# A change to a kernel

A Trainium2 kernel in raw Bass. Each change is traced through the code before it is run; then its result is given, and at the end why.

## The inputs

From the reference program:

~~~python
D_MODEL = 1024
BATCH = 1
SEQ = 512
DEPTH = 1
DEC_BATCH = 8
DEC_SEQ = 1
PAST_LEN = 2048
PAGE_SIZE = 128
HEAD_DIM = 64
D_MIX = D_MODEL
GROUP_W = D_MIX // 4
C_CONV = GROUP_W
H_NSA = GROUP_W // HEAD_DIM
H_MOBA = GROUP_W // HEAD_DIM
C_POOL = GROUP_W
CONV_W = 31
L_CMP = 32
CMP_STRIDE = 16
L_SEL = 64
N_SEL = 16
WINDOW = 512
MOBA_BLOCK = 256
MOBA_TOPK = 3
POOL_WINDOWS = (2, 4, 8, 16)
POOL_GROUPS = len(POOL_WINDOWS)
POOL_GW = C_POOL // POOL_GROUPS
POOL_MAX = max(POOL_WINDOWS)
D_FF = 4 * D_MODEL
ALPHA = (2 * DEPTH) ** 0.25
BETA = (8 * DEPTH) ** -0.25
LN_EPS = 1e-5
Q_CHUNK = 64
WIN_QBLOCK = 128
ATTN_SCALE = HEAD_DIM ** -0.5
N_CONV_IN = 2 * C_CONV
N_NSA_Q = H_NSA * HEAD_DIM
N_NSA_KV = 6 * HEAD_DIM
N_NSA_G = 3 * H_NSA
N_MOBA_IN = 3 * H_MOBA * HEAD_DIM
N_POOL_IN = C_POOL
N_IN = N_CONV_IN + N_NSA_Q + N_NSA_KV + N_NSA_G + N_MOBA_IN + N_POOL_IN
IN_SPLITS = tuple(int(s) for s in np.cumsum([N_CONV_IN, N_NSA_Q, N_NSA_KV, N_NSA_G, N_MOBA_IN]))
~~~

The reference program's inputs, by name, type and shape:

~~~text
x_prompt: float32 [1, 512, 1024]
x_sample: float32 [8, 1, 1024]
cache_moba_kv: float32 [1, 160, 128, 2, 4, 64]
cache_nsa_kv: float32 [1, 160, 128, 4, 64]
state_nsa_win: float32 [1, 8, 512, 2, 64]
state_conv: float32 [1, 8, 30, 256]
state_pool: float32 [1, 8, 15, 256]
page_table: int32 [8, 16]
w_in: float32 [1, 1024, 2188]
conv_dw: float32 [1, 31, 256]
conv_dw_b: float32 [1, 256]
conv_ln_g: float32 [1, 256]
conv_ln_b: float32 [1, 256]
conv_pw: float32 [1, 256, 256]
nsa_cmp_pos: float32 [1, 2, 32, 64]
nsa_cmp_w1: float32 [1, 2, 2048, 64]
nsa_cmp_w2: float32 [1, 2, 64, 64]
pool_w: float32 [1, 4, 64, 64]
pool_scale: float32 [1, 256]
w_out: float32 [1, 1024, 1024]
ln1_g: float32 [1, 1024]
ln1_b: float32 [1, 1024]
w_up: float32 [1, 1024, 4096]
w_down: float32 [1, 4096, 1024]
ln2_g: float32 [1, 1024]
ln2_b: float32 [1, 1024]
~~~

## The kernel

This version passes the check below. Parts that the changes do not touch are left out, as marked.

~~~python
import concourse.bass as bass
from concourse import mybir
from contextlib import ExitStack
import numpy as np
F32 = mybir.dt.float32
F32R = mybir.dt.float32r
BF16 = mybir.dt.bfloat16
I32 = mybir.dt.int32
ALU = mybir.AluOpType
ACT = mybir.ActivationFunctionType
AX = mybir.AxisListType
P = 128
D = 1024
KT = D // P
T, B = 512, 8
NT = T + B
HALF = NT // 2
NX = NT + 2
H, HD = 4, 64
PAGE, PAGES = 128, 16
NPOOL = 160
NCHUNK = 128
NCMP = NCHUNK - 1
NCMP_P = T // 16 - 1
NSELB = 33
CW = 31
ALPHA = 2.0 ** 0.25
EPS = 1e-5
NEG = -1e30
FF = 4 * D
NG = 4
QT = T // P
S_CMP, S_Q, S_KSEL, S_KWIN, S_V, S_GATE, S_CA, S_CG, S_PO, S_MQ, S_MK, S_MV = 0, 1, 3, 4, 5, 6, 7, 9, 11, 13, 15, 17
NSLOT = 19
PANEL_SLOT = [S_CA, S_CG, S_CMP, S_Q, S_Q + 1, S_CA + 1, S_CG + 1, S_PO, S_PO + 1, S_MQ, S_MQ + 1,
              S_KSEL, S_V, S_MK, S_MK + 1, S_MV, S_MV + 1]
NSA_PANEL = 5
N_IN_PANELS = len(PANEL_SLOT)
NGATE, GW = 12, 32
ROW_SLOTS = [(S_GATE, S_KSEL, S_V, S_KWIN), (S_Q, S_Q + 1, S_MQ, S_MQ + 1), (S_MK, S_MK + 1, S_MV, S_MV + 1)]
MIX_SLOT = [S_CA, S_CA + 1, S_Q, S_Q + 1, S_MQ, S_MQ + 1, S_PO, S_PO + 1]
MIX_ORDER = [0, 1, 6, 7, 2, 3, 4, 5]
OUT0 = N_IN_PANELS
FFN = []
# ... lines 45 to 47 left out
N_PANELS = FF0 + len(FFN)
LAST = N_PANELS - KT
AHEAD = [(LAST - 6,), (LAST - 5,), (LAST - 4,), (LAST - 3,), (LAST - 2,), (LAST - 1, LAST, LAST + 1), (LAST + 2, LAST + 3), (LAST + 4, LAST + 5)]
UPS_END = FF0 + max(_q for _q, _f in enumerate(FFN) if _f[0] == "up") + 1
NRAW, NW = 3, 2
NCONSTS = 7
C_ID, C_COVER, C_DELTA, C_HM, C_INVC, C_INVW, C_PICK, C_GSUM, C_HM4 = 0, 128, 161, 169, 173, 205, 207, 223, 235
NCONST = 239
M_ID, M_ROW, M_COL, M_CMP = 0, HD, HD + 2 * P, HD + 4 * P
NMASK = (M_CMP + T) // 2
V_DW, V_DWB, V_CG, V_CB, V_PS, V_G1, V_B1, V_G2, V_B2, V_POS, V_W2, V_PW, V_PO = (
    0, 62, 64, 66, 68, 70, 78, 86, 94, 102, 134, 198, 710)
NVEC = 966
ROWS = [r for _i in range(QT) for r in [("cmp", 0, _i)] + [(_k, _t, _i) for _k in ("sel", "win") for _t in range(2)]]
NR0 = len(ROWS)
ROWS += [("moba", _t, _i) for _i in reversed(range(QT)) for _t in range(2)]
NR = len(ROWS)
COLS = [c for _t in range(2) for c in [("cmp", _t, 0)] + [(_k, _t, _j) for _k in ("sel", "win") for _j in range(QT)]]
COLS += [("moba", _t, _j) for _t in range(2) for _j in range(QT)]
NC = len(COLS)
OUTS_OF = [("nsa", 0), ("nsa", 1), ("moba", 0), ("moba", 1)]
BRANCH = {"cmp": 0, "sel": 1, "win": 2, "moba": 3}
def out_of(n):
    kind, t, j = COLS[n]
    return OUTS_OF.index(("moba" if kind == "moba" else "nsa", t))
COL_FIRST = [n == 0 or out_of(n) != out_of(n - 1) for n in range(NC)]
COL_LAST = [n == NC - 1 or out_of(n) != out_of(n + 1) for n in range(NC)]
MU = B * 4
MB = MU // 2
def col_banks(n):
    return (0, 3) if COLS[n][0] == "moba" and n % 2 else (4, 5)
ATT_PANEL = 13
ROW_PIECES = (4, 9, 9, 6)
MB1, PAIR_T = 10, 10.5
SELV_POOL = (1, 3, 5)
NCN = sum(c[0] != "moba" for c in COLS)
ALONE = CW
TAPS = [(k, 0) for k in range(ALONE)]
for _q in range(CW):
    TAPS += [(ALONE + _q, 0)] * (ALONE + _q < CW) + [(_q, 1)]
TAPS_BEHIND = {1: 6, 2: 6, 3: 6, 4: 6, 5: 7, 6: 8, 7: 8, 8: 8, 9: 7}
PIECES = 4
def timeline():
    tl = [("load_x", 0), ("load_panel", 1), ("load_small", 0), ("load_panel", 2), ("load_w1", 0)]
# ... lines 92 to 108 left out
    def spread(atoms, extras):
        out = []
        n = len(atoms)
        for q, s in enumerate(atoms):
            out.append(s)
            out += [e for e in extras[q * len(extras) // n:(q + 1) * len(extras) // n] if e]
        return out
    def pieces(i, first, n, extras):
        out = [s for s in panel(i) if s[0] not in ("mm", "evac")]
        atoms = [s for q in range(n) for s in (("mm", i, q, n), ("row", first + q))]
        if i == ATT_PANEL:
            r = [s for s in atoms if s[0] == "row"]
            m = [("mm", i, q, KT) for q in range(KT)]
            return (out + m[:1] + [("kv", B)] + m[1:3] + [("csc", 0)] + m[3:4] + [("zcols", 0)] + m[4:6] + r[:1] + m[6:7] + r[1:2] + m[7:8]
                    + [("evac", i)] + extras + r[2:])
        if i == N_IN_PANELS - 1:
            atoms = [s for q in range(n) for s in (("mm", i, q, n + 2), ("row", first + q))]
            return out + spread(atoms, extras) + [("lse", 0), ("lse", 1)] + [("mm", i, q, n + 2) for q in (n, n + 1)] + [("evac", i)]
        return out + spread(atoms[:-1] + [("evac", i), atoms[-1]], extras)
    def merged(*streams):
        steps = [s for stream in streams for s in stream]
        return [s for _, s in sorted(steps, key=lambda p: p[0])]
# ... lines 131 to 133 left out
    M = lambda lo, hi: [s for g in range(lo, hi) for s in (("mu", g), None, ("mt", g), None, ("mp", g), None)]
# ... lines 135 to 208 left out
    cols = []
# ... lines 210 to 220 left out
    def tail(n, m):
        out = {1: [("xsum", n)]}.get(m, [])
        out = out + [("pre", n, k) for k in {2: (3, 4), 3: (5,), 4: (6, 7)}.get(m, ())]
        return out + [("xs", n, k) for k in {2: (0,), 3: (1, 2), 4: (3, 4), 5: (5,), 6: (6,), 7: (7,)}.get(m, ())]
# ... lines 225 to 227 left out
        step = panel(i)
        if i == FF0:
            at_ = step.index(("evac", i))
            step[at_:at_] = [("ln", 0), ("lnv", 0)]
        tl += step
        if i - FF0 < KT:
            tl.append(("x1", i - FF0))
        if 0 <= i - FF0 - 2 < KT:
            tl.append(("x1a", i - FF0 - 2))
    tl += [("split", LAST + 6), ("split", LAST + 7)]
    behind = {KT: [("ln", 1)], KT + 1: [("lnv", 1), ("ysub", 0)]}
    behind |= {KT + 2 + q: [("y", 0, 2 * q), ("y", 0, 2 * q + 1)] for q in range(KT // 2)}
    for q in range(2 * KT):
        h, k = q // KT, q % KT
        tl += [("mmh", q)] + ([("smean", 1 + h)] if k == 2 else []) + [("evach", q)] + tail(1 + h, k) + behind.get(q, [])
    tl += [("ln", 2), ("lnv", 2), ("ysub", 1)] + [("y", 1, k) for k in range(KT)]
    return tl
TL = timeline()
Y_POOL_SUB = (3, 4, 5, 6, 7)
ACC = []
for _s in TL:
    if _s[0] == "mm" and (len(_s) == 2 or _s[2] == 0):
        ACC.append(("mm", _s[1]))
    if _s[0] == "mmh":
        ACC.append(_s)
    if _s[0] in ("pool", "cmean", "cvar") or _s == ("gate", 1):
        ACC.append(_s)
    if _s[0] == "cpw":
        ACC += [("cpw", 0), ("cpw", 1)]
NACC1 = ACC.index(("mm", OUT0))
NACC0 = ACC.index(("mm", ATT_PANEL))
NACCF = ACC.index(("mm", FF0))
PAIR = [1 if NACC0 <= n < NACC1 else (n + (n < NACC0)) % 2 if n < NACCF else (0, 1, 3)[(n - NACCF) % 3] for n in range(len(ACC))]
PAIR = [-1 if k[0] == "mmh" else p for k, p in zip(ACC, PAIR)]
ACC_NO = {k: n for n, k in enumerate(ACC)}
def split_no(n):
    return PIECES + n
def reader(key):
    kind, n = key
    if kind == "mm":
        return int(n >= OUT0)
    if kind == "mmh":
        return 1
    return {"pool": 0, "gate": 0, "cmean": 1, "cvar": 0, "cpw": 0}[kind]
def nread(key):
    r = reader(key)
    return sum(reader(k) == r for k in ACC[:ACC_NO[key] + 1])
USES = [[], [], [], []]
# ... lines 276 to 287 left out
def nth(bank, step):
    return USES[bank].index(step)
def build(nc, a, o):
    ctx = ExitStack()
    with ctx:
        def sem(name):
            return ctx.enter_context(nc.semaphore(name))
        at = [16512]
        def place(name, shape, dt=F32, offset=None):
            size = 4
            for s in shape[1:]:
                size *= s
            if offset is None:
                offset = at[0]
                at[0] += (size + 31) // 32 * 32
            return nc.alloc_sbuf_tensor_at(name, shape, dt, offset=offset)
        o_xres = at[0]
        xres = place("xres", [P, KT, NT])
# ... lines 306 to 322 left out
        PT = place("PT", [P, 2, 2, T], F32, o_a + 16384)
        XR = place("XR", [P, QT, P], F32, o_a + 16384 + 4096)
# ... lines 325 to 327 left out
        WB = place("WB", [B, 11, P], F32, o_op + 2 * NT * 4)
# ... lines 329 to 338 left out
        xsum, qsum, dmul, dmean = (lnt[:, q, :] for q in range(4))
        def last_sum(n, k):
            return ("mmh", (n - 1) * KT + k) if n else ("mm", OUT0 + k)
        def centred(eng, n, k):
            if k < 3:
                eng.wait_ge(ln_d, 3 * n + k + 1)
            else:
                read(eng, last_sum(n, k))
        def part_of(n):
            return slice((n - 1) * HALF, n * HALF) if n else slice(0, NT)
        def sums_before(n):
            return n * (KT - 2) + (n > 0)
# ... lines 351 to 360 left out
        def wslot(i):
            if i >= LAST:
                k = i - LAST
                return X0 + k if k < 4 else Z0 if k == KT - 1 else wslot(LAST - 7 + k)
            return i % NW if i < OUT0 else (i - OUT0) % (NW + 1)
        def wtiles(low, i):
            s = wslot(i)
            if s < NW:
                return (wH, wL)[low][:, s]
            if s == NW:
                return (wH3, wL3)[low][:, :, :]
            return (wHx, wLx)[low][:, s - X0] if s < Z0 else (wHz, wLz)[low][:, :, :]
        def wuser(i):
            return max([m for m in range(i) if wslot(m) == wslot(i)], default=None)
# ... lines 375 to 381 left out
        OM = place("OM", [P, MB, HD], F32, o_a)
# ... lines 383 to 395 left out
        mask_words = place("mask_words", [P, NMASK], F32, o_vec + (V_PW + 146) * 4)
# ... lines 397 to 399 left out
        QM = place("QM", [P, 2, B, 36])
# ... lines 401 to 442 left out
        masks = mask_words[:, :].bitcast(BF16)
# ... lines 444 to 449 left out
        psum = ctx.enter_context(nc.psum_tensor("psum", [P, 8, 512], F32))
        def acc(key):
            p = PAIR[ACC_NO[key]]
            return psum[:, 2 * p:2 * p + 2, :]
        def read(eng, key):
            eng.wait_ge(acc_read[reader(key)], nread(key))
        def bank_read(eng, k, step):
            eng.wait_ge(bfree[k], nth(k, step) + 1)
# ... lines 458 to 462 left out
        win_in, state_in, masks_in = sem("win_in"), sem("state_in"), sem("masks_in")
# ... lines 464 to 470 left out
        vch, ach, pch, vtap, vln = sem("vector_chain"), sem("scalar_chain"), sem("gpsimd_chain"), sem("tap_done"), sem("ln_scaled")
# ... lines 472 to 476 left out
        glu_done, conv_done = sem("glu_done"), sem("conv_done")
# ... lines 478 to 482 left out
        pool_d, pool_mm = sem("pool_d"), sem("pool_mm")
        cm_mm, csq_done, cv_mm, cn_done, cth, cact, cpw_mm = (
            sem("cm_mm"), sem("csq_done"), sem("cv_mm"), sem("cn_done"), sem("cth"), sem("cact"), sem("cpw_mm"))
# ... lines 486 to 498 left out
        ln_mm, ln_d, ln_sq, lnv_mm, ln_std, ln_n, ln_h, ln_l = (
            sem("ln_mm"), sem("ln_d"), sem("ln_sq"), sem("lnv_mm"), sem("ln_std"), sem("ln_n"), sem("ln_h"), sem("ln_l"))
        xsum_done, smean_mm, dsum_done, qsum_done, ln_dsq, ln_var, ln_r, ln_c, ln_e, ln_m, up_t, wcol_done, ln_pre = (
            sem("xsum_done"), sem("smean_mm"), sem("dsum_done"), sem("qsum_done"), sem("ln_dsq"), sem("ln_var"), sem("ln_r"),
            sem("ln_c"), sem("ln_e"), sem("ln_m"), sem("up_t"), sem("wcol_done"), sem("ln_pre"))
# ... lines 504 to 506 left out
        def _(sp_):
            def load_panel(i):
                if i >= NRAW:
                    sp_.wait_ge(l_done, split_no(i - NRAW))
                if OUT0 <= i < OUT0 + NRAW:
                    sp_.wait_ge(spv_mm, i - OUT0 + 1)
                dst = raw[:, i % NRAW, :]
                sp_.dma_start(dst, a["panels"][i]).then_inc(raw_in[i % NRAW], 16)
            def pages(first, n):
                return nc.values_load_multi_w_load_instructions(
                    page_ids[0:1, first:first + n], [mybir.EngineType.SP])[1]
            def load_unit(q):
                for p, v in enumerate(pages(q * 4, 4)):
                    sp_.dma_start(moba_ring[q % 4][:, p, :],
                                  a["moba_pages"][bass.ds(v, 1)].rearrange("a p n -> (a p) n")).then_inc(moba_in[q % 4], 16)
            for kind, n, *part in TL:
                if kind == "load_panel":
                    load_panel(n)
                elif kind == "load_x" and n == 0:
                    for k in range(KT):
                        sp_.dma_start(xres[:, k, :], a["xT"][:, k, :]).then_inc(xk_in[k], 16)
                        if k < 2:
                            half = slice(k * KT * P // 2, (k + 1) * KT * P // 2)
# ... lines 530 to 538 left out
                    sp_.wait_ge(ids_in, 16)
                elif kind == "load_state":
                    sp_.dma_start(sc[:, :, :, :], a["state_convT"]).then_inc(state_in, 16)
                    sp_.dma_start(sp[:, :, :, :], a["state_poolT"]).then_inc(state_in, 16)
                elif kind == "load_nsa":
                    if n == 1:
                        sp_.wait_ge(cmp_mm, 1)
                    if n >= 2:
                        sp_.wait_ge(ssel_mm, n - 1)
                    for p, v in enumerate(pages(n * PAGES, PAGES)):
                        sp_.dma_start(nsa_ring[:, n % 2, p, :],
                                      a["nsa_pages"][bass.ds(v, 1)].rearrange("a p n -> (a p) n")).then_inc(nsa_in[n % 2], 16)
                elif kind == "load_post":
                    sp_.wait_ge(ssel_mm, B)
                    sp_.wait_ge(kc_done, B + 1)
                    sp_.dma_start(winK[:, :, :], a["winK"]).then_inc(win_in, 16)
                    sp_.dma_start(winV[:, :, :, :], a["winV"]).then_inc(win_in, 16)
                    load_unit(2)
                    load_unit(3)
                elif kind == "out_early":
                    read(sp_, ("mm", PANEL_SLOT.index(S_PO + 1)))
                    sp_.dma_start(o["z_cmp"], zT[:, S_CMP, :]).then_inc(out_early, 16)
                    sp_.dma_start(o["pool_prompt"], zT[:, S_PO:S_PO + 2, T - 15:T]).then_inc(out_early, 16)
                elif kind == "out_conv":
                    sp_.wait_ge(glu_done, 4)
                    sp_.dma_start(o["conv_prompt"], zc[:, :, T:T + CW - 1]).then_inc(out_conv, 16)
                    sp_.dma_start(o["conv_sample"], sc[:, :, :, :]).then_inc(out_conv, 16)
                    sp_.wait_ge(pool_d, 1)
                    sp_.dma_start(o["pool_sample"], sp[:, :, :, :]).then_inc(out_conv, 16)
                elif kind == "load_lo":
                    sp_.wait_ge(conv_done, 1)
                    sp_.wait_ge(vtap, len(TAPS))
                    sp_.wait_ge(cpw_mm, 2)
                    sp_.wait_ge(pool_mm, 2)
                    sp_.dma_start(mask_words[:, :], a["masks"]).then_inc(masks_in, 16)
                    sp_.wait_ge(out_conv, 16 * 3)
                    load_unit(0)
                    load_unit(1)
                elif kind == "out_z":
                    read(sp_, ("mm", N_IN_PANELS - 1))
                    sp_.dma_start(o["z_ksel"], zT[0:HD, S_KSEL, :]).then_inc(out_z, 16)
                    sp_.dma_start(o["z_kwin"], zT[0:HD, S_KWIN, :]).then_inc(out_z, 16)
                    sp_.dma_start(o["z_v"], zT[:, S_V, :]).then_inc(out_z, 16)
                    sp_.dma_start(o["z_moba"], zT[:, S_MK:S_MK + 4, :]).then_inc(out_z, 16)
                elif kind == "zrow" and n == 0:
                    bank_read(sp_, 0, ("zrow", 0))
                    sp_.dma_start(o["win_sample"][:, T - 1, 0:HD], zs[:, 3, 0:HD]).then_inc(out_rows, 16)
                    sp_.dma_start(o["win_sample"][:, T - 1, HD:P], zs[:, 2, HD:P]).then_inc(out_rows, 16)
                elif kind == "mp" and 2 * n + 4 < MU:
                    sp_.wait_ge(mp_mm, n + 1)
# ... lines 589 to 595 left out
                elif kind == "load_x" and n == 1:
                    sp_.wait_ge(st_mm, 2 * B)
                    sp_.dma_start(xres[:, :, :], a["xT"]).then_inc(x_in, 16)
                elif kind == "ln" and n == 0:
                    sp_.dma_start(o["win_sample"][:, 0:T - 1, :], a["state_win"][:, 1:T, :]).then_inc(out_state, 16)
                elif kind == "y":
                    k, cols = part[0], part_of(n + 1)
                    sp_.wait_ge(ln_n, KT + KT * n + k + 1)
                    sp_.dma_start(o["y"][:, k, cols], xres[:, k, cols]).then_inc(out_y, 16)
            sp_.wait_ge(out_state, 16)
            sp_.wait_ge(out_z, 16 * 4)
# ... lines 607 to 611 left out
        def _(pe):
            mm = nc.tensor.matmul
            def acc_wait(key):
                n = ACC_NO[key]
                last = [m for m in range(n) if PAIR[m] == PAIR[n]]
                if last:
                    read(pe, ACC[last[-1]])
                if n == NACCF + 2:
                    pe.wait_ge(ln_var, 1)
                if n >= NACC1 and n < NACC1 + 2:
                    for k in range(3):
                        pe.wait_ge(bfree[k], len(USES[k]))
            def gate(g):
                if g == 0:
                    pe.wait_ge(gate_in, 16)
                for hf in range(2):
                    for j in range(4):
                        k = 4 * g + j
                        if hf == 0:
                            pe.wait_ge(xk_in[k], 16)
                        last = mm(acc(("gate", 1))[32 * j:32 * j + 32, hf, 0:HALF], wgate[:, k * GW:(k + 1) * GW],
                                  xres[:, k, hf * HALF:(hf + 1) * HALF], start=(g == 0), stop=(g == 1), skip_group_check=True)
                if g == 1:
                    last.then_inc(gate_mm, 1)
# ... lines 636 to 688 left out
            def compress(rhs, n, halves=range(2)):
                for kv in halves:
                    for r in range(8):
                        last = mm(psum[:, 4, kv * 256:kv * 256 + n], w1[:, kv * 8 + r, :], rhs(kv, r),
                                  start=(r == 0), stop=(r == 7))
                if kv:
                    last.then_inc(cmp_mm, 1)
            def cmp_kv(idx, n):
                pe.wait_ge(hid_done, idx + 1)
                if idx:
                    pe.wait_ge(kc_done, idx)
                mm(psum[0:HD, 5, 0:n], vec[0:HD, V_W2:V_W2 + HD], hu[0:HD, 0, 0:n], start=True, stop=True)
                mm(psum[0:n, 5, 256:256 + HD], hu[HD:P, 0, 0:n], vec[HD:P, V_W2:V_W2 + HD], start=True, stop=True).then_inc(kv_mm, 1)
            def sel_scores(b):
                if b:
                    pe.wait_ge(ssel_sub, b)
                for j in range(4):
                    for half in range(2):
                        rows = slice(HD * half, HD * half + HD)
                        last = mm(psum[32 * j:32 * j + 32, 6 + half, 0:4 * HD], (QNa, QNb)[half][rows, b, :],
                                  nsa_ring[rows, b % 2, 4 * j:4 * j + 4, P:192], start=True, stop=True, skip_group_check=True)
                last.then_inc(ssel_mm, 1)
            def row(n):
# ... lines 712 to 715 left out
                elif n == 0:
                    pe.wait_ge(gate_t, 1)
                    pe.wait_ge(vn_done, 1)
                    pe.wait_ge(masks_in, 16)
                if kind == "cmp":
                    for s in range(2):
# ... lines 722 to 798 left out
            def bank(k, step):
                n = nth(k, step)
                if n:
                    pe.wait_ge(bfree[k], n)
                else:
                    read(pe, ACC[max(m for m in range(NACC1) if PAIR[m] == k // 2)])
# ... lines 805 to 807 left out
            for step in TL:
# ... lines 809 to 868 left out
                elif kind == "pool":
                    acc_wait(step)
                    pe.wait_ge(pool_d, n + 1)
                    for hf in range(2):
                        last = mm(acc(step)[:, hf, 0:HALF], vec[:, V_PO + n * P:V_PO + (n + 1) * P], pb[:, hf * HALF:(hf + 1) * HALF],
                                  start=True, stop=True)
                    last.then_inc(pool_mm, 1)
                elif kind in ("cmean", "cvar"):
                    acc_wait(step)
                    if kind == "cmean":
                        pe.wait_ge(conv_done, 1)
                        pe.wait_ge(vtap, len(TAPS))
                    else:
                        pe.wait_ge(csq_done, 1)
# ... lines 883 to 887 left out
                elif kind == "cpw":
                    pe.wait_ge(cact, 1)
                    for m in range(2):
                        acc_wait(("cpw", m))
                        for hf in range(2):
                            for t in range(2):
                                last = mm(acc(("cpw", m))[:, hf, 0:HALF], vec[:, V_PW + t * 256 + m * P:V_PW + t * 256 + (m + 1) * P],
                                          yc[:, t, hf * HALF:(hf + 1) * HALF], start=(t == 0), stop=(t == 1))
                        last.then_inc(cpw_mm, 1)
                elif kind == "csc":
                    bank(0, step)
# ... lines 899 to 993 left out
                elif kind == "spv":
# ... lines 995 to 1000 left out
                    V = selV[b]
# ... lines 1002 to 1040 left out
                elif kind == "smean":
                    if n == 0:
                        pe.wait_ge(cexp_done, NC)
                        pe.wait_ge(o_done, len(OUTS_OF))
                    else:
                        pe.wait_ge(ln_c, 1)
                    pe.wait_ge(xsum_done, n + 1)
                    for hf in range(2) if n == 0 else (n - 1,):
                        last = mm(psum[:, 4 + hf, 0:HALF], mean1024[:, :], xsum[:, hf * HALF:(hf + 1) * HALF], start=True, stop=True)
                    last.then_inc(smean_mm, 1)
                elif kind == "ln":
                    if n == 1:
                        read(pe, ACC[max(m for m in range(len(ACC)) if PAIR[m] == 3)])
                    for bank0, buf, last_tile, done, sig in ((4, xsum, xres[:, KT - 1, :], dsum_done, ln_mm), (6, qsum, sqb[:, (KT - 1) % 2, :], qsum_done, lnv_mm)):
# ... lines 1055 to 1057 left out
                        if n:
                            if bank0 == 4:
                                centred(pe, n, KT - 1)
                            else:
                                pe.wait_ge(ln_sq, (n + 1) * KT)
                            last = mm(psum[:, bank0 + n - 1, 0:HALF], mean1024[:, :], last_tile[:, part_of(n)], start=False, stop=True)
                        last.then_inc(sig, 1)
        @block.scalar
        def _(act):
            fn = nc.scalar.activation
            steps = [0]
            def chain(ins):
                steps[0] += 1
                ins.then_inc(ach, 1)
                act.wait_ge(ach, steps[0])
            def zview(ap):
                return ap.rearrange("p (a b) -> p a b", a=2)
            up_no = 0
            for step in TL:
                kind, n, *part = step
                if kind == "xsplit":
                    act.wait_ge(xk_in[n], 16)
                    fn(opH[:, n, :], xres[:, n, :], ACT.Copy).then_inc(xh_done, 1)
                elif kind == "split":
                    if part and part[0] < PIECES // 2:
# ... lines 1083 to 1190 left out
                elif kind == "pool":
                    act.wait_ge(pool_mm, n + 1)
                    act.wait_ge(out_early, 32)
                    fn(zview(zT[:, S_PO + n, :]), acc(step)[:, :, 0:HALF], ACT.Copy, scale=vec[:, V_PS + n:V_PS + n + 1]).then_inc(acc_read[0], 1)
# ... lines 1195 to 1205 left out
                elif kind == "cpw":
                    for m in range(2):
                        act.wait_ge(cpw_mm, m + 1)
                        fn(zview(zT[:, S_CA + m, :]), acc(("cpw", m))[:, :, 0:HALF], ACT.Copy, scale=0.5).then_inc(acc_read[0], 1)
                elif kind == "csc":
# ... lines 1211 to 1257 left out
                elif kind == "msplit":
# ... lines 1259 to 1264 left out
                    if n == 6:
                        act.wait_ge(o_done, len(OUTS_OF))
                        bank_read(act, 1, ("finm", 0))
                    k = MIX_ORDER[n]
                    fn(opH[:, k, :], zT[:, MIX_SLOT[k], :], ACT.Copy).then_inc(mixh, 1)
                elif kind == "evac" and n >= FF0 and FFN[n - FF0][0] == "up":
# ... lines 1271 to 1274 left out
                    if m == 0 and g >= 2:
                        act.wait_ge(mm_done, FF0 + FFN.index(("down", g - 2, KT - 1)) + 1)
                    fn(hidH[g % 2][:, m, :], relu[:, up_no % 2, :], ACT.Square).then_inc(hidh_done, 1)
                    up_no += 1
                elif kind == "xs":
# ... lines 1280 to 1283 left out
                        fn(oxH[:, :, NT], vec[:, V_B1:V_B1 + KT], ACT.Copy)
                        fn(oxH[:, :, NT + 1], vec[:, V_G1:V_G1 + KT], ACT.Copy).then_inc(ln_h, 1)
                    centred(act, n, k)
                    if n == 0:
                        fn(oxH[:, k, 0:NT], xres[:, k, :], ACT.Copy, scale=vec[:, V_G1 + k:V_G1 + k + 1]).then_inc(ln_h, 1)
                    if k >= 2:
                        act.wait_ge(qsum_done, sums_before(n) + max(k - 2, 1))
                    fn(sqb[:, k % 2, part_of(n)], xres[:, k, part_of(n)], ACT.Square).then_inc(ln_sq, 1)
                elif kind == "lnv":
                    act.wait_ge(ln_mm, n + 1)
                    cols = part_of(n)
                    if n == 0:
                        fn(zview(dmul), psum[:, 4:6, 0:HALF], ACT.Square).then_inc(ln_dsq, 1)
                        fn(zview(dmean), psum[:, 4:6, 0:HALF], ACT.Copy).then_inc(ln_c, 1)
                    else:
                        fn(dmul[:, cols], psum[:, 3 + n, 0:HALF], ACT.Square).then_inc(ln_dsq, 1)
                        fn(dmean[:, cols], psum[:, 3 + n, 0:HALF], ACT.Copy).then_inc(ln_c, 1)
                    act.wait_ge(ln_var, n + 1)
                    fn(std[:, cols], std[:, cols], ACT.Sqrt, bias=epsc).then_inc(ln_std, 1)
                elif kind == "x1a":
                    act.wait_ge(ln_m, n + 1)
                    fn(xres[:, n, :], xres[:, n, :], ACT.Identity, bias=vec[:, V_B1 + n:V_B1 + n + 1],
                       scale=vec[:, V_G1 + n:V_G1 + n + 1]).then_inc(ln_n, 1)
                elif kind == "y":
                    k, cols = part[0], part_of(n + 1)
                    act.wait_ge(vln, (KT + 3) * n + 4 + k)
                    fn(xres[:, k, cols], xres[:, k, cols], ACT.Identity, bias=vec[:, V_B2 + k:V_B2 + k + 1],
                       scale=vec[:, V_G2 + k:V_G2 + k + 1]).then_inc(ln_n, 1)
        @block.gpsimd
        def _(pool):
            steps = [0]
            def chain(ins):
                steps[0] += 1
                ins.then_inc(pch, 1)
                pool.wait_ge(pch, steps[0])
            for buf, value in ((mean1024[:, :], 1.0 / D), (mean256[:, :], 1.0 / 256), (onesc, 1.0), (epsc, EPS),
                               (QNa[:, :, :], 0.0), (QNb[:, :, :], 0.0), (QM[:, :, :, :], 0.0)):
                nc.gpsimd.memset(buf, value).then_inc(const_done, 1)
            up_no = 0
            for kind, n, *part in TL:
                if kind == "pdiff":
# ... lines 1325 to 1332 left out
                    else:
                        pool.wait_ge(pool_mm, 1)
                    def double(dst, src, w):
                        copy(dst[:, 0:w], src[:, 0:w])
                        chain(tt(dst[:, w:T], src[:, w:T], src[:, 0:T - w], ALU.add))
# ... lines 1338 to 1352 left out
                    chain(nc.gpsimd.tensor_scalar(pb[:, T:NT], pb[:, T:NT], cst[:, C_INVW + n:C_INVW + n + 1], None, ALU.mult))
                    tt(pb[:, :], pb[:, :], x, ALU.subtract).then_inc(pool_d, 1)
                if kind == "mp" and 2 * n + 5 < MU:
                    if n == 0:
# ... lines 1357 to 1371 left out
                elif kind == "xsum":
                    if n:
                        pool.wait_ge(ln_mm, 1)
                    read(pool, last_sum(n, 1))
                    cols = part_of(n)
                    nc.gpsimd.tensor_tensor(xsum[:, cols], xres[:, 0, cols], xres[:, 1, cols], ALU.add).then_inc(xsum_done, 1)
                elif kind == "xs" and 1 <= part[0] < KT - (n > 0):
                    k, cols = part[0], part_of(n)
                    centred(pool, n, k)
                    if k > 1:
                        pool.wait_ge(dsum_done, sums_before(n) + k - 1)
                    nc.gpsimd.tensor_tensor(xsum[:, cols], xres[:, 0, cols] if k == 1 else xsum[:, cols], xres[:, k, cols], ALU.add).then_inc(dsum_done, 1)
                    pool.wait_ge(ln_sq, n * KT + k + 1)
                    if k > 1:
                        pool.wait_ge(qsum_done, sums_before(n) + k - 1)
                    nc.gpsimd.tensor_tensor(qsum[:, cols], sqb[:, 0, cols] if k == 1 else qsum[:, cols], sqb[:, k % 2, cols], ALU.add).then_inc(qsum_done, 1)
                elif kind == "x1":
                    if n == 0:
                        pool.wait_ge(ln_c, 1)
                        pool.wait_ge(ln_r, 1)
                        pool.wait_ge(ln_l, KT + 1)
                        pool.wait_ge(ln_sq, KT)
                    nc.gpsimd.tensor_tensor(xres[:, n, :], xres[:, n, :], dmean, ALU.subtract).then_inc(ln_e, 1)
                    pool.wait_ge(ln_e, n + 1)
                    nc.gpsimd.tensor_tensor(xres[:, n, :], xres[:, n, :], std[:, :], ALU.mult).then_inc(ln_m, 1)
                elif kind == "ysub":
                    pool.wait_ge(ln_c, n + 2)
                    pool.wait_ge(ln_sq, (n + 2) * KT)
                    cols = part_of(n + 1)
                    for k in Y_POOL_SUB:
                        nc.gpsimd.tensor_tensor(xres[:, k, cols], xres[:, k, cols], dmean[:, cols], ALU.subtract).then_inc(ln_e, 1)
                elif kind == "evac" and n >= FF0 and FFN[n - FF0][0] == "up":
                    pool.wait_ge(relu_done, up_no + 1)
# ... lines 1405 to 1409 left out
        def _(dve):
            tt, ts, stt, red = nc.vector.tensor_tensor, nc.vector.tensor_scalar, nc.vector.scalar_tensor_tensor, nc.vector.tensor_reduce
            steps = [0]
            def chain(ins):
                steps[0] += 1
                ins.then_inc(vch, 1)
                dve.wait_ge(vch, steps[0])
            def zview(ap):
                return ap.rearrange("p (a b) -> p a b", a=2)
            def spread(ap, m):
                return ap.unsqueeze(len(ap.shape)).to_broadcast(list(ap.shape) + [m])
            def spread_at(ap, axis, m):
                shape = list(ap.shape)
                return ap.unsqueeze(axis).to_broadcast(shape[:axis] + [m] + shape[axis:])
            up_no = hid_no = 0
            taps = 0
            for step in TL:
                kind, n, *part = step
                if kind == "xsplit":
                    dve.wait_ge(xh_done, n + 1)
                    tt(opL[:, n, :], xres[:, n, :], opH[:, n, :].bitcast(F32), ALU.subtract).then_inc(xl_done, 1)
                elif kind == "split":
                    dve.wait_ge(h_done, part[0] + 1 if part else split_no(n))
                    cols = slice(part[0] * 2 * P, (part[0] + 1) * 2 * P) if part else slice(0, KT * P)
                    tt(wtiles(1, n).rearrange("p a b -> p (a b)")[:, cols], raw[:, n % NRAW, cols],
                       wtiles(0, n).rearrange("p a b -> p (a b)")[:, cols].bitcast(F32), ALU.subtract).then_inc(l_done, 1)
                elif kind == "xc":
                    if n == 0:
# ... lines 1438 to 1495 left out
                elif kind == "taps":
                    for k, t in TAPS[n[0]:n[1]]:
                        w = vec[:, V_DW + t * CW + k:V_DW + t * CW + k + 1]
                        if k == 0:
                            ts(yc[:, t, 0:T], zc[:, t, 0:T], w, vec[:, V_DWB + t:V_DWB + t + 1], ALU.mult, ALU.add).then_inc(vtap, 1)
                        else:
                            dve.wait_ge(vtap, 1 + max(m for m in range(taps) if TAPS[m][1] == t))
                            stt(yc[:, t, 0:T], zc[:, t, k:k + T], w, yc[:, t, 0:T], ALU.mult, ALU.add).then_inc(vtap, 1)
                        taps += 1
                elif kind == "taps_s":
                    if n == 0:
                        tmp = Vn[:, 0, :, :].rearrange("p a b -> p (a b)")[:, 0:B * CW].rearrange("p (b k) -> p b k", b=B)
                        for t in range(2):
                            chain(tt(tmp, sc[:, t], spread_at(vec[:, V_DW + t * CW:V_DW + (t + 1) * CW], 1, B), ALU.mult))
                            chain(red(yc[:, t, T:NT], tmp, AX.X, ALU.add))
                            last = ts(yc[:, t, T:NT], yc[:, t, T:NT], vec[:, V_DWB + t:V_DWB + t + 1], None, ALU.add)
                        last.then_inc(conv_done, 1)
                elif kind == "zcols":
                    dve.wait_ge(gate_t, 1)
# ... lines 1515 to 1517 left out
                elif kind == "row":
# ... lines 1519 to 1521 left out
                    if n == 0:
                        dve.wait_ge(cpw_mm, 2)
                    if rkind == "cmp":
                        nm = nmR[:, i, 0:H]
# ... lines 1526 to 1534 left out
                elif kind == "lse":
                    lo, hi = ((0, NGATE), (NGATE, 16))[n]
                    L = lR[:, :, lo:hi]
# ... lines 1538 to 1545 left out
                    tt(XR[:, :, :].rearrange("p i (c r) -> p i c r", c=8)[:, :, :, lo:hi], spread_at(nmR[:, :, lo:hi], 2, 8), spread_at(L, 2, 8),
                       ALU.subtract).then_inc(x_done, 1)
                elif kind == "lset":
                    dve.wait_ge(xth_done, 1)
# ... lines 1550 to 1630 left out
                elif kind == "stat":
                    NM, LL = eb[:, 0], eb[:, 1]
# ... lines 1633 to 1647 left out
                elif kind == "statm":
                    NM, LL = eb[:, 0], eb[:, 1]
# ... lines 1650 to 1657 left out
                elif kind == "own":
                    NM, LL = eb[:, 0], eb[:, 1]
# ... lines 1660 to 1671 left out
                elif kind in ("comba", "combm"):
                    NM, LL, E = eb[:, 0], eb[:, 1], eb[:, 2]
# ... lines 1674 to 1778 left out
                elif kind == "msplit":
# ... lines 1780 to 1782 left out
                    k = MIX_ORDER[n]
                    tt(opL[:, k, :], zT[:, MIX_SLOT[k], :], opH[:, k, :].bitcast(F32), ALU.subtract).then_inc(mixl, 1)
                elif kind == "evac" and OUT0 <= n < FF0:
                    dve.wait_ge(mm_done, n + 1)
# ... lines 1787 to 1789 left out
                elif kind == "evac" and n >= FF0:
                    fkind, g, m = FFN[n - FF0]
                    if fkind == "up":
# ... lines 1793 to 1799 left out
                        dve.wait_ge(wcol_done, up_no + 1)
                        stt(buf, dmul, wcol[:, up_no % 3, 1:2], buf, ALU.mult, ALU.subtract).then_inc(up_t, 1)
                        up_no += 1
                    if hid_no < up_no - (fkind == "up"):
                        dve.wait_ge(sq_done, hid_no + 1)
                        dve.wait_ge(hidh_done, hid_no + 1)
                        hg, hm_ = [(g_, m_) for k_, g_, m_ in FFN if k_ == "up"][hid_no]
                        tt(hidL[hg % 2][:, hm_, :], hsq[:, hid_no % 2, :], hidH[hg % 2][:, hm_, :].bitcast(F32), ALU.subtract).then_inc(hid_l_done, 1)
                        hid_no += 1
                    if fkind == "down":
# ... lines 1810 to 1821 left out
                elif kind == "pre":
                    k = part[0]
                    dve.wait_ge(smean_mm, n + 1)
                    if n == 0:
                        dve.wait_ge(x_in, 16)
                        stt(zview(xres[:, k, :]), psum[:, 4:6, 0:HALF], -4.0 / ALPHA, zview(xres[:, k, :]), ALU.mult, ALU.add).then_inc(ln_pre, 1)
                    else:
                        x = xres[:, k, part_of(n)]
                        stt(x, psum[:, 3 + n, 0:HALF], -4.0, x, ALU.mult, ALU.add).then_inc(ln_pre, 1)
                    dve.wait_ge(ln_pre, n * 5 + k - 2)
                elif kind == "xs":
                    k = part[0]
                    dve.wait_ge(smean_mm, n + 1)
                    if k < 3:
                        read(dve, last_sum(n, k))
                        if n == 0:
                            stt(zview(xres[:, k, :]), psum[:, 4:6, 0:HALF], -4.0, zview(xres[:, k, :]), ALU.mult, ALU.add).then_inc(ln_d, 1)
                        else:
                            x = xres[:, k, part_of(n)]
                            stt(x, psum[:, 3 + n, 0:HALF], -4.0, x, ALU.mult, ALU.add).then_inc(ln_d, 1)
                    if n == 0:
                        if k == 0:
                            dve.wait_ge(out_z, 16 * 4)
                            dve.wait_ge(ln_h, 1)
                            for q, at_ in enumerate((V_B1, V_G1)):
                                last = tt(oxL[:, :, NT + q], vec[:, at_:at_ + KT], oxH[:, :, NT + q].bitcast(F32), ALU.subtract)
                            last.then_inc(ln_l, 1)
                        dve.wait_ge(ln_h, k + 2)
                        centred(dve, n, k)
                        stt(oxL[:, k, 0:NT], xres[:, k, :], vec[:, V_G1 + k:V_G1 + k + 1], oxH[:, k, 0:NT].bitcast(F32),
                            ALU.mult, ALU.subtract).then_inc(ln_l, 1)
                elif kind == "lnv":
                    dve.wait_ge(lnv_mm, n + 1)
                    dve.wait_ge(ln_dsq, n + 1)
                    cols = part_of(n)
                    if n == 0:
                        tt(zview(std[:, :]), psum[:, 6:8, 0:HALF], zview(dmul), ALU.subtract).then_inc(ln_var, 1)
                    else:
                        tt(std[:, cols], psum[:, 5 + n, 0:HALF], dmul[:, cols], ALU.subtract).then_inc(ln_var, 1)
                        dve.wait_ge(ln_c, n + 1)
                        dve.wait_ge(ln_sq, (n + 1) * KT)
                        for k in (0, 1, 2):
                            tt(xres[:, k, cols], xres[:, k, cols], psum[:, 3 + n, 0:HALF], ALU.subtract).then_inc(vln, 1)
                    dve.wait_ge(ln_std, n + 1)
                    if n == 0:
                        chain(nc.vector.reciprocal(std[:, :], std[:, :]))
                        dve.wait_ge(ln_c, 1)
                        tt(dmul, dmean, std[:, :], ALU.mult).then_inc(ln_r, 1)
                        dve.wait_ge(ln_r, 1)
                    else:
                        nc.vector.reciprocal(std[:, cols], std[:, cols]).then_inc(ln_r, 1)
                        dve.wait_ge(ln_r, n + 1)
                elif kind == "y":
                    k, cols = part[0], part_of(n + 1)
                    if k in Y_POOL_SUB:
                        dve.wait_ge(ln_e, KT + len(Y_POOL_SUB) * n + Y_POOL_SUB.index(k) + 1)
                    else:
                        dve.wait_ge(vln, (KT + 3) * n + 3)
                    tt(xres[:, k, cols], xres[:, k, cols], std[:, cols], ALU.mult).then_inc(vln, 1)
def layouts(x):
    f = lambda v: np.ascontiguousarray(v)
    xT = np.concatenate([x["x_prompt"].reshape(T, D), x["x_sample"].reshape(B, D)], 0).T
    w_in = x["w_in"][0]
    c0 = np.cumsum([0, 512, 256, 384, 12, 768, 256])
    kv, mo = c0[2], c0[4]
    r = lambda lo, n=P: list(range(lo, lo + n))
    cols = {S_CMP: r(kv), S_KSEL: r(kv + 128, 64) + r(kv + 256, 64), S_V: r(kv + 192, 64) + r(kv + 320, 64)}
    for t in range(2):
        cols[S_Q + t] = r(c0[1] + t * P)
        cols[S_CA + t] = r(c0[0] + t * P)
        cols[S_CG + t] = r(c0[0] + 256 + t * P)
        cols[S_PO + t] = r(c0[5] + t * P)
        for s, base in ((S_MQ, 0), (S_MK, 256), (S_MV, 512)):
            cols[s + t] = r(mo + base + t * P)
    def panel(w, rows, c):
        return w[rows][:, c].reshape(KT, P, len(c)).transpose(1, 0, 2)
# ... lines 1898 to 1917 left out
    def put(at, v, rows=slice(0, P)):
        v = np.asarray(v).reshape(v.shape[0], -1)
        vec[rows, at:at + v.shape[1]] = v
# ... lines 1921 to 1936 left out
    def rows(v):
        v = np.pad(v, ((0, 0), (0, 1), (0, 0)))
        return f(v.transpose(2, 0, 1).reshape(2, P, B, v.shape[1]).transpose(1, 0, 2, 3))
# ... lines 1940 to 1943 left out
    masks = [np.eye(HD)]
# ... lines 1945 to 1948 left out
    mask_words = f(np.tile(high, (2, 1))).view(np.float32)
# ... lines 1950 to 1976 left out
OUTS = {"y": (P, KT, NT), "z_cmp": (P, NT), "z_ksel": (HD, NT), "z_kwin": (HD, NT), "z_v": (P, NT), "z_moba": (P, 4, NT),
        "win_sample": (B, T, P), "conv_prompt": (P, 2, CW - 1), "conv_sample": (P, 2, B, CW),
        "pool_prompt": (P, 2, 15), "pool_sample": (P, 2, B, 16)}
def kernel(**inputs):
# ... lines 1981 to 1985 left out
    a = {k[3:]: nc.dram_tensor(k, v.shape, mybir.dt.from_np(v.dtype), kind="ExternalInput").ap() for k, v in arrays.items()}
    o = {k: nc.dram_tensor("out_" + k, s, F32, kind="ExternalOutput").ap() for k, s in OUTS.items()}
# ... lines 1988 to 2005 left out
~~~

## The check

Each version is built for the chip and then run in the instruction-level simulator with its race detector on. The run must end, and the outputs must be finite and agree with the reference within bounds. A version can fail by a data race, a semaphore race, a deadlock, NaN or inf, wrong values, a read of memory that it has not written, or a refusal by the build. The simulator fills memory that was never written with NaN and refuses most reads of bytes that still belong to an earlier tile. The race detector takes semaphore waits and drains, with what follows from them, as order. Queue order serves between TensorE's matmuls and transposes, except in the row-tile case below; on another engine it does not order a compute instruction's write after an earlier compute instruction's read, whatever the distance. It also counts as data races, when nothing orders them, two engines on one PSUM bank and 32-partition quadrant, reads included; two matmuls from different row tiles of one tiling mode into one bank and quadrant; and two Pool instructions in which different Q7 cores both read or both write the same 16 partitions, the cores being counted from each operand's start partition. A wait on an engine's compute instruction covers its earlier compute instructions. Most reads of SBUF or PSUM bytes last written under another tensor's name are refused, padding included.

## Change 1, to the kernel above

~~~diff
--- before.py
+++ after.py
@@ -240,10 +240,14 @@
     for q in range(2 * KT):
         h, k = q // KT, q % KT
         tl += [("mmh", q)] + ([("smean", 1 + h)] if k == 2 else []) + [("evach", q)] + tail(1 + h, k) + behind.get(q, [])
-    tl += [("ln", 2), ("lnv", 2), ("ysub", 1)] + [("y", 1, k) for k in range(KT)]
+    tl += [("ln", 2), ("lnv", 2)] + [("y", 1, k) for k in range(KT)]
     return tl
 TL = timeline()
 Y_POOL_SUB = (3, 4, 5, 6, 7)
+Y_SUB, Y_MUL = [], []
+for _q in range(KT):
+    Y_SUB.append(KT + 3 + (_q + 1 if _q < 4 else 2 * _q - 2))
+    Y_MUL.append(KT + 3 + (2 * _q + 5 if _q < 4 else _q + 9))
 ACC = []
 for _s in TL:
     if _s[0] == "mm" and (len(_s) == 2 or _s[2] == 0):
@@ -551,6 +555,11 @@
                 elif kind == "load_post":
                     sp_.wait_ge(ssel_mm, B)
                     sp_.wait_ge(kc_done, B + 1)
+                    sp_.wait_ge(conv_done, 1)
+                    sp_.wait_ge(vtap, len(TAPS))
+                    sp_.wait_ge(cpw_mm, 2)
+                    sp_.wait_ge(pool_mm, 2)
+                    sp_.dma_start(mask_words[:, :], a["masks"]).then_inc(masks_in, 16)
                     sp_.dma_start(winK[:, :, :], a["winK"]).then_inc(win_in, 16)
                     sp_.dma_start(winV[:, :, :, :], a["winV"]).then_inc(win_in, 16)
                     load_unit(2)
@@ -566,11 +575,6 @@
                     sp_.wait_ge(pool_d, 1)
                     sp_.dma_start(o["pool_sample"], sp[:, :, :, :]).then_inc(out_conv, 16)
                 elif kind == "load_lo":
-                    sp_.wait_ge(conv_done, 1)
-                    sp_.wait_ge(vtap, len(TAPS))
-                    sp_.wait_ge(cpw_mm, 2)
-                    sp_.wait_ge(pool_mm, 2)
-                    sp_.dma_start(mask_words[:, :], a["masks"]).then_inc(masks_in, 16)
                     sp_.wait_ge(out_conv, 16 * 3)
                     load_unit(0)
                     load_unit(1)
@@ -1306,7 +1310,7 @@
                        scale=vec[:, V_G1 + n:V_G1 + n + 1]).then_inc(ln_n, 1)
                 elif kind == "y":
                     k, cols = part[0], part_of(n + 1)
-                    act.wait_ge(vln, (KT + 3) * n + 4 + k)
+                    act.wait_ge(vln, Y_MUL[k] if n else 4 + k)
                     fn(xres[:, k, cols], xres[:, k, cols], ACT.Identity, bias=vec[:, V_B2 + k:V_B2 + k + 1],
                        scale=vec[:, V_G2 + k:V_G2 + k + 1]).then_inc(ln_n, 1)
         @block.gpsimd
@@ -1851,16 +1855,21 @@
                         stt(oxL[:, k, 0:NT], xres[:, k, :], vec[:, V_G1 + k:V_G1 + k + 1], oxH[:, k, 0:NT].bitcast(F32),
                             ALU.mult, ALU.subtract).then_inc(ln_l, 1)
                 elif kind == "lnv":
+                    cols = part_of(n)
+                    if n == 2:
+                        dve.wait_ge(ln_mm, n + 1)
+                        dve.wait_ge(ln_sq, (n + 1) * KT)
+                        for k in (0, 1):
+                            tt(xres[:, k, cols], xres[:, k, cols], psum[:, 3 + n, 0:HALF], ALU.subtract).then_inc(vln, 1)
                     dve.wait_ge(lnv_mm, n + 1)
                     dve.wait_ge(ln_dsq, n + 1)
-                    cols = part_of(n)
                     if n == 0:
                         tt(zview(std[:, :]), psum[:, 6:8, 0:HALF], zview(dmul), ALU.subtract).then_inc(ln_var, 1)
                     else:
                         tt(std[:, cols], psum[:, 5 + n, 0:HALF], dmul[:, cols], ALU.subtract).then_inc(ln_var, 1)
                         dve.wait_ge(ln_c, n + 1)
                         dve.wait_ge(ln_sq, (n + 1) * KT)
-                        for k in (0, 1, 2):
+                        for k in (0, 1, 2) if n == 1 else (2, 3):
                             tt(xres[:, k, cols], xres[:, k, cols], psum[:, 3 + n, 0:HALF], ALU.subtract).then_inc(vln, 1)
                     dve.wait_ge(ln_std, n + 1)
                     if n == 0:
@@ -1873,11 +1882,15 @@
                         dve.wait_ge(ln_r, n + 1)
                 elif kind == "y":
                     k, cols = part[0], part_of(n + 1)
-                    if k in Y_POOL_SUB:
-                        dve.wait_ge(ln_e, KT + len(Y_POOL_SUB) * n + Y_POOL_SUB.index(k) + 1)
+                    if n:
+                        dve.wait_ge(vln, Y_SUB[k])
+                    elif k in Y_POOL_SUB:
+                        dve.wait_ge(ln_e, KT + Y_POOL_SUB.index(k) + 1)
                     else:
-                        dve.wait_ge(vln, (KT + 3) * n + 3)
+                        dve.wait_ge(vln, 3)
                     tt(xres[:, k, cols], xres[:, k, cols], std[:, cols], ALU.mult).then_inc(vln, 1)
+                    if n and k < 4:
+                        tt(xres[:, k + 4, cols], xres[:, k + 4, cols], dmean[:, cols], ALU.subtract).then_inc(vln, 1)
 def layouts(x):
     f = lambda v: np.ascontiguousarray(v)
     xT = np.concatenate([x["x_prompt"].reshape(T, D), x["x_sample"].reshape(B, D)], 0).T
~~~

### Trace

1. The hunks, in order.
- Timeline tail: `("ysub", 1)` is dropped, so GpSimd's five subtractions on `xres` columns 260:520 and their `ln_e` increments go.
- New lists `Y_SUB`, `Y_MUL`: counts on `vln`.
- SP `load_post` gains the waits on `conv_done`, `vtap`, `cpw_mm`, `pool_mm` and the DMA into `mask_words` (`masks_in`).
- SP `load_lo` loses the same five lines.
- ScalarE `y`: the wait on `vln` becomes `Y_MUL[k]` for n = 1 and `4 + k` for n = 0.
- VectorE `lnv`, n = 2: two new subtractions for k = 0, 1 read `psum[:, 5, 0:HALF]` behind `ln_mm` and `ln_sq`. The later loop covers k = 2, 3.
- VectorE `y`: new waits, and for n = 1, k < 4 a subtraction of `dmean` from `xres[:, k + 4, cols]`.

2. Counts on `vln`. Only VectorE increments it in the printed lines. `lnv` 1 gives 1..3. The eight `y` steps with n = 0 give 4..11, and 11 = KT + 3. `lnv` 2 gives 12, 13 (k = 0, 1) and 14, 15 (k = 2, 3). The `y` steps with n = 1 then give:
- k = 0: multiply 16, subtract on tile 4 is 17
- k = 1: 18, tile 5 is 19
- k = 2: 20, tile 6 is 21
- k = 3: 22, tile 7 is 23
- k = 4..7: multiplies 24, 25, 26, 27

`Y_SUB` = 11 + (1, 2, 3, 4, 6, 8, 10, 12) = 12, 13, 14, 15, 17, 19, 21, 23. `Y_MUL` = 11 + (5, 7, 9, 11, 13, 14, 15, 16) = 16, 18, 20, 22, 24, 25, 26, 27. Both match the list. For n = 0 the old waits `4 + k`, `3` and `KT + index + 1` are reproduced. Each multiply waits for its own subtraction, and each ScalarE affine waits for its own multiply.

3. Values and operands. Each of the eight tiles in columns 260:520 has the mean subtracted once: tiles 0..3 from bank 5, tiles 4..7 from `dmean`, which ScalarE copies from bank 5. The PSUM form has one PSUM input and an fp32 SBUF output, which is legal for VectorE. The `dmean` form has two SBUF inputs of shape [128, 260], both starting at partition 0, so no quadrant mismatch arises. `dmean[:, cols]` is written by `fn(dmean[:, cols], psum[:, 3 + n, 0:HALF], ACT.Copy).then_inc(ln_c, 1)`, and VectorE passes `dve.wait_ge(ln_c, n + 1)` = 3 in `lnv` 2 before any `y` step. That read is covered.

4. Earlier readers of `xres` before the new in-place writes. ScalarE's squares are covered by `dve.wait_ge(ln_sq, (n + 1) * KT)` = 24. TensorE's read of `xres[:, KT - 1, cols]` is the matmul that raises `ln_mm` to 3, which the new block waits for. GpSimd's `xsum` reads tiles 0..6 and raises `dsum_done`. ScalarE's `act.wait_ge(qsum_done, sums_before(n) + max(k - 2, 1))` at k = 7 needs the fifth `qsum`, which follows GpSimd's reads up to tile 5 only. Tile 6 depends on TensorE's wait on `dsum_done`, in lines 1055 to 1057, which are left out. Tiles 0 and 1, written first, are closed by `ln_sq` = 24 through that `qsum_done` wait.

5. Bank 5 in `lnv` 2: who reads it, and behind what? TensorE writes it in `("ln", 2)`: `mm(psum[:, bank0 + n - 1, 0:HALF], ...)` with bank0 = 4, n = 2, then `ln_mm` = 3. ScalarE runs `act.wait_ge(ln_mm, n + 1)`, then `fn(dmul[:, cols], psum[:, 3 + n, 0:HALF], ACT.Square).then_inc(ln_dsq, 1)` and the copy with `ln_c`. Both read bank 5, partitions 0..127, columns 0:260. The new VectorE block runs `dve.wait_ge(ln_mm, n + 1)`, `dve.wait_ge(ln_sq, 24)`, then reads `psum[:, 5, 0:HALF]` twice over the same partitions.

6. Does anything order those VectorE reads against ScalarE's two reads?
- VectorE after ScalarE: `ln_sq` = 24 is raised by the square in `("xs", 2, 7)`, which stands before `lnv` 2 in ScalarE's stream. A wait covers earlier instructions of that engine, not later ones. The waits `ln_dsq` = 3 and `ln_c` = 3 now come after the new block. In the passing version the only VectorE read of bank 5 in this step sat behind `dve.wait_ge(ln_c, n + 1)`; for k = 2, 3 it still does, for k = 0, 1 it does not.
- ScalarE after VectorE: its only wait before the two reads is `ln_mm` = 3. TensorE reaches that matmul through `centred(pe, 2, 7)` and the left-out waits, all of which precede the new block, since the block itself waits on `ln_mm` = 3. ScalarE next waits on VectorE at `ln_var`, after its reads.

So both engines are released by the same increment and neither waits for the other. The Trainium skill, "PSUM — Partial Sum Buffer", states that two engines on one bank and quadrant collide even when both only read, with an error raised and wrong data read. The check counts this pairing as a data race. It involves all four quadrants and holds whatever the timing.

7. The moved mask load. `mask_words` lies over `vec` from `V_PW + 146` = 344 for `NMASK` = (64 + 512 + 512) // 2 = 544 words, up to 888. That covers parts of `V_PW` (198..710) and `V_PO` (710..966). Their readers are the `cpw` and `pool` matmuls, and `cpw_mm` = 2 and `pool_mm` = 2 move along with the DMA. The first reader is behind `pe.wait_ge(masks_in, 16)` in `row(0)`. Could SP now block on work that follows row 0? `load_post` waits for `ssel_mm` = 8 and `kc_done` = 9. In the `ATT_PANEL` sequence `("kv", B)` comes before `r[:1]`, which fits `kc_done` = 9. Where the `sel_scores` steps, `cpw`, `pool`, `load_post` and `load_lo` stand in `TL` is in left-out lines, so a cycle can be neither shown nor excluded.

8. Waits that leave `load_lo`. `load_unit(0)` and `load_unit(1)` keep only `out_conv` = 48, which covers `glu_done` = 4 and `pool_d` = 1. If `load_post` precedes `load_lo` on SP, the four moved waits still precede those loads. If it follows, the ring slots could overwrite `zc`, `yc` or `pb` while they are read. The placement of `moba_ring` and the order are left out, so this stays open.

9. Waits that leave with `("ysub", 1)`: GpSimd's `ln_c` = 3 and `ln_sq` = 24. VectorE holds both itself. `ln_e` ends at 13, and the highest remaining wait is KT + 5 = 13 for n = 0. SP's `ln_n` count is unchanged at 8 + 16. Nothing waits for an increment that was removed.

10. Weighing. The counts, values and operand rules hold. The unordered ScalarE and VectorE reads of bank 5 in `lnv` 2 are certain on every schedule that reaches the last normalisation. The points of steps 7 and 8 would come earlier but rest on unseen lines; step 8 would also be a data race, step 7 a deadlock. The forecast is a data race, a PSUM bank conflict on bank 5.

Verdict before the run: it fails with a data race (chance of passing: 4 in 100).

### Result

The version failed with a data race.

~~~text
PsumBankConflict: PSUM bank conflict (core 0): DVE READ(psum) and the earlier Activation READ(psum) both use PSUM bank 5, partitions 0-31, and nothing orders them: the earlier instruction is Activation instruction #465 and engine DVE is only synchronized with Activation instructions through #463.
Prior Instruction I-9855 : ACT Activation out=[dt.float32@lnt_83_set+1820:[[2080, 128], [1, 260]]] in=[dt.float32@psum_set+2560:[[4096, 128], [1, 260]], 0, 1, 0] func=ActivationFunctionType.Copy  update:S[ln_c]++1
Current Instruction I-12558 : DVE TensorTensor wait:S[ln_sq]>=24 out=[dt.float32@xres_49_set+260:[[4160, 128], [1, 260]]] in=[dt.float32@xres_49_set+260:[[4160, 128], [1, 260]], dt.float32@psum_set+2560:[[4096, 128], [1, 260]]] op=AluOpType.subtract  update:S[ln_scaled]++1
~~~

## Trying a fix

Step 6 of the trace found this fault. Activation #465 is the `ln_c` copy, and offset 2560 = 5 * 512 is bank 5. `ln_sq` >= 24 synchronizes DVE only through #463. The new block lacks `ln_c` = 3, which covers the `dmul` square too.

~~~diff
--- before.py
+++ after.py
@@ -1859,4 +1859,5 @@
                     if n == 2:
                         dve.wait_ge(ln_mm, n + 1)
+                        dve.wait_ge(ln_c, n + 1)
                         dve.wait_ge(ln_sq, (n + 1) * KT)
                         for k in (0, 1):
~~~

The third `ln_c` increment follows both ScalarE reads of bank 5, so all four VectorE subtractions come after them. ScalarE reaches that increment after `ln_mm` = 3 and waits for `ln_var` only later, so no cycle arises. No count changes, and the early subtractions stay ahead of `lnv_mm`. The run had already reached the last normalisation, which speaks for the moved mask load; only the final `y` steps could still hide a fault, and their printed counts agree. Chance of passing: 94 in 100.

The patched version passed the check.

The pass confirms that the wait for `ln_c` = 3 closes the conflict and hides no other fault that the check finds; it was not run on a chip. The patch cures the fault and gives up the overlap of the first two subtractions with ScalarE's reads. "only the final `y` steps could still hide a fault" is too narrow: the `std` subtraction, the k = 2, 3 subtractions and the reciprocal in `lnv` 2 also still lay ahead.

## Why change 1 failed

The rule is in the message and in the Trainium skill, "PSUM — Partial Sum Buffer": two engines must not touch one bank and quadrant unordered, even if both only read. Before the change, `dve.wait_ge(ln_c, n + 1)` stood ahead of all three subtractions. That page reports an error status and wrong read data when such reads overlap on trn2, so a run on the chip could go wrong too.

The trace in hindsight. The forecast was right, and steps 5 and 6 decided it. In step 3, "before any `y` step" holds only for the steps with n = 1, which are the ones that read `dmean`, since those with n = 0 stand before `lnv` 2. Steps 4, 7 and 8 rested on left-out lines: TensorE's wait on `dsum_done`, the order of `load_post` and `load_lo` in `TL`, and the placement of `moba_ring`. The failing run reached `lnv` 2 and the patched version ran to the end, so the deadlock doubted in step 7 does not occur. The patch touches neither SP step nor the order of the `y` steps, so the patched version keeps the lines doubted in steps 4 and 8, and the check accepts them there.

To carry over. When an engine's access to a PSUM bank is moved earlier, list the other engines' accesses to the same bank and quadrant, reads included, and check that the waits order each of them against the moved access. A wait on the producing matmul alone releases both readers together.
